# A change to a kernel

A Trainium2 kernel in Tile. Each change is traced through the code before it is run; then its result is given, and at the end why.

## The inputs

From the reference program:

~~~python
D_MODEL = 1024
BATCH = 1
SEQ = 1024
DEPTH = 1
CTX_LEN = 256
GRID_W = 64
D_MIX = D_MODEL
D_ATTN = D_MIX // 2
D_CONV = D_MIX - D_ATTN
HEAD_DIM = 64
N_Q_HEADS = D_ATTN // HEAD_DIM
N_KV_HEADS = 2
GROUP = N_Q_HEADS // N_KV_HEADS
ROPE_AXIS_DIM = HEAD_DIM // 2
ROPE_THETA = 10000.0
Q_BLOCK = 128
CONV_WIDTH = 31
CONV_PAD = (CONV_WIDTH - 1) // 2
EPS = 1e-6
Q_LO, Q_HI = 0, D_ATTN
K_LO, K_HI = Q_HI, Q_HI + N_KV_HEADS * HEAD_DIM
V_LO, V_HI = K_HI, K_HI + N_KV_HEADS * HEAD_DIM
ZA_LO, ZA_HI = V_HI, V_HI + D_ATTN
GLU_LO, GLU_HI = ZA_HI, ZA_HI + 2 * D_CONV
ZC_LO, ZC_HI = GLU_HI, GLU_HI + D_CONV
D_IN = ZC_HI
kernel_name = "hybrid_gqa_conformer_prefix_dit_layer"
_drawn_inputs = setup_inputs
def setup_inputs(seed: int = 0) -> dict:
    key = jax.random.key(seed)
    ks = jax.random.split(key, 20)
    nrm = jax.random.normal
    f32 = jnp.float32
    return {
        "x": nrm(ks[0], (BATCH, SEQ, D_MODEL), f32),
        "c": nrm(ks[1], (BATCH, D_MODEL), f32),
        "ctx": nrm(ks[2], (BATCH, CTX_LEN, D_MODEL), f32),
        "c_ctx": nrm(ks[3], (D_MODEL,), f32),
        "w_mod": nrm(ks[4], (DEPTH, D_MODEL, 3 * D_MODEL), f32) * D_MODEL ** -0.5,
        "b_mod": nrm(ks[5], (DEPTH, 3 * D_MODEL), f32) * 0.02,
        "norm_w": 1.0 + 0.05 * nrm(ks[6], (DEPTH, D_MODEL), f32),
        "w_in": nrm(ks[7], (DEPTH, D_MODEL, D_IN), f32) * D_MODEL ** -0.5,
        "q_norm_w": 1.0 + 0.05 * nrm(ks[8], (DEPTH, HEAD_DIM), f32),
        "k_norm_w": 1.0 + 0.05 * nrm(ks[9], (DEPTH, HEAD_DIM), f32),
        "conv_w": nrm(ks[10], (DEPTH, CONV_WIDTH, D_CONV), f32) * CONV_WIDTH ** -0.5,
        "conv_b": nrm(ks[11], (DEPTH, D_CONV), f32) * 0.02,
        "conv_ln_w": 1.0 + 0.05 * nrm(ks[12], (DEPTH, D_CONV), f32),
        "conv_ln_b": nrm(ks[13], (DEPTH, D_CONV), f32) * 0.02,
        "w_pw": nrm(ks[14], (DEPTH, D_CONV, D_CONV), f32) * D_CONV ** -0.5,
        "b_pw": nrm(ks[15], (DEPTH, D_CONV), f32) * 0.02,
        "w_out": nrm(ks[16], (DEPTH, D_MIX, D_MODEL), f32) * D_MIX ** -0.5,
    }
def setup_inputs(seed=0):
    import zlib
    import numpy as np
    out = dict(_drawn_inputs(seed))
    spreads = {}
    factors = {'ctx': 6.54,
     'b_mod': 3.93,
     'norm_w': 3.327,
     'q_norm_w': 8.0,
     'k_norm_w': 8.0,
     'conv_b': 8.0,
     'conv_ln_w': 4.802,
     'conv_ln_b': 8.0,
     'b_pw': 8.0}
    for name, (base, spread) in spreads.items():
        noise = np.random.default_rng([zlib.crc32(name.encode()), seed]).standard_normal(out[name].shape)
        drawn = base * np.exp(spread * noise) if base else spread * noise
        out[name] = __import__('jax').numpy.asarray(drawn.astype(out[name].dtype))
    for name, factor in factors.items():
        out[name] = (out[name] * factor).astype(out[name].dtype)
    return out
~~~

## The kernel

This version passes the check below.

~~~python
from contextlib import ExitStack
import numpy as np
import concourse.bass as bass
import concourse.tile as tile
from concourse import mybir
from concourse.masks import make_identity
F32 = mybir.dt.float32
F32R = mybir.dt.float32r
BF16 = mybir.dt.bfloat16
AF = mybir.ActivationFunctionType
ALU = mybir.AluOpType
AX = mybir.AxisListType
PSUM = bass.MemoryType.PSUM
DRAM = bass.MemoryType.DRAM
P = 128
D = 1024
S = 1024
CTX = 256
NK = 8
DH = 64
KEYS = S + CTX
NKT = KEYS // P
CW = 31
PAD = (CW - 1) // 2
EPS = 1e-6
Q0, K0, ZA0, A0, G0, ZC0 = 0, 512, 768, 1280, 1792, 2304
ORDER = {
    "qa00": 0.0, "qb00": 1.04, "ma00": 2.04, "mb00": 2.2, "mc00": 2.74, "ex00": 3.76, "qa01": 3.85, "qb01": 4.53,
    "ma01": 4.67, "qa10": 4.92, "mb01": 5.68, "mc01": 5.74, "ex01": 6.68, "ma10": 7.84, "qb10": 7.85, "tr00": 9.04,
    "hi00": 9.12, "mb10": 9.25, "mc10": 9.58, "qa11": 10.61, "tr01": 10.82, "lo00": 11.28, "ex10": 11.29,
    "ra01": 11.91, "ma11": 11.95, "qb11": 12.11, "mb11": 12.21, "tr02": 12.52, "ra02": 12.61, "tr03": 12.72,
    "mc11": 12.89, "ex11": 13.94, "tr04": 14.13, "hi01": 14.29, "ra03": 15.32, "hi02": 15.33, "rz0": 15.73,
    "lo01": 16.12, "hi04": 16.52, "tr10": 16.57, "lo04": 16.94, "hi10": 17.07, "lo10": 17.18, "tr11": 17.88,
    "tr12": 18.15, "lo02": 18.2, "ra11": 18.85, "ra12": 19.38, "hi11": 19.67, "tr13": 19.76, "pv00": 19.87,
    "hi12": 19.92, "pv01": 19.97, "gs0": 19.98, "tr14": 20.25, "hi03": 20.45, "ra13": 20.56, "lo03": 21.12,
    "hi14": 22.35, "lo14": 23.44, "pv02": 23.58, "pv03": 24.18, "lo11": 25.13, "pv04": 25.21, "ol0": 25.34,
    "lo12": 25.5, "ad0": 26.34, "hi13": 26.94, "pv10": 27.39, "pv11": 27.57, "lo13": 28.72, "rz1": 29.84,
    "pv12": 30.43, "pv13": 30.65, "gs1": 30.74, "pv14": 31.13, "ol1": 32.16, "gt": 32.99, "ad1": 33.15, "mu": 33.33,
    "mh": 35.48, "ml": 36.74,
}
PERIOD = 13.4
ORDER0 = "qa00"
QTAG = {1: "acc", 2: "t", 3: "acc"}
QP = (-2.0, -1.99), (3.9, 3.91), (7.09, 7.19)
QN = 1.32, 7.57, 8.5
QS = 6.0, 11.0, 13.45
QT = 4.0
TAP, AHEAD = 1.33, 3.0
NPT = 0, 5, 5, 5
MODE = "DRRRD"
TAIL = 15 * PERIOD
CLOSE = 14
LN = 21.19, 23.45, 23.51, 27.61, 30.37, 30.38
SILU = 24.23
FIN = [], [(0, 0)], [(0, 1)], [(0, 2), (1, 0), (1, 1)]
OA = 23.31, 25.5, 31.35
WP = 8
MODF = 3
TLO = ['dp', 'pp', 'pp', 'dd', 'dd', 'dd', 'pd', 'dd']
START = (
    "L0 X0 L1 Q0 C0 W0 X1 Q1 L2 D0 Q2 R2 R0 L3 L4 Q3 R3 S0 | R1 C1 P00 P10 U00 W1 Q5 D1 M00 Q6 Q7 Q4 U10 R5 R4 R6 "
    "P20 R7 C2 M10 T3 P01 P11 V D2 U01 M01 P21 U11 C3 L5 M11 T4 D3 U20 C4 T5 U21 M21 M20 D4 L6 P30 U30 M30 C5 S1 "
    "P31 D5 T6 U31 L7 M31 P40 P50 U40 P41 M40 U41 C6 T7 D6 U50 M41 C7 P60 P51 D7 U51 U60 M50 P61 U61 M60 M51 P70 "
    "U70 P71 M61 U71 M70 M71"
)
class Layer:
    def __init__(self, ctx, tc, a):
        self.tc, self.nc, self.a = tc, tc.nc, a
        pool = lambda name, **kw: ctx.enter_context(tc.tile_pool(name=name, **kw))
        self.cst = pool("cst", bufs=1)
        self.big = pool("big", bufs=34)
        self.e5 = pool("e5", bufs=4)
        self.wk = pool("wk", bufs=8)
        self.sm = pool("sm", bufs=6)
        self.dram = pool("dram", bufs=1, space=DRAM)
        self.conv_queue, self.tap_queue = [], []
        self.t_pe = self.t_dve = 0.0
    def b4(self, shape, name, dt=F32):
        return self.big.tile(shape, dt, tag="b", name=name)
    def w2(self, shape, name, dt=F32):
        return self.wk.tile(shape, dt, tag="w", name=name)
    def small(self, shape, name, tag, bufs=4):
        return self.sm.tile(shape, F32, tag=tag, name=name, bufs=bufs)
    def bank(self, tag, name, dt=F32):
        raise NotImplementedError
    def split(self, hi, lo, src, hi_on="act", lo_on="dve"):
        nc = self.nc
        if hi_on == "act":
            nc.scalar.activation(hi, src, AF.Copy)
        else:
            nc.vector.tensor_copy(out=hi, in_=src)
        eng = nc.gpsimd if lo_on[0] == "p" else nc.vector
        eng.tensor_sub(out=lo, in0=src, in1=hi.bitcast(F32))
    def rstd(self, out, ss, scale):
        nc = self.nc
        n = out.shape[1]
        nc.vector.tensor_scalar(out=out, in0=ss, scalar1=scale, scalar2=EPS, op0=ALU.mult, op1=ALU.add)
        nc.gpsimd.tensor_tensor(out=out, in0=out, in1=self.mhalf[:, 0:n], op=ALU.pow)
    def pace(self, pe, dve):
        self.t_pe += pe
        for _ in range(round(pe / 5)):
            if self.tap_queue:
                self.tap_queue.pop(0)[1]()
        while self.conv_queue and self.t_dve + TAP <= self.t_pe + AHEAD:
            self.conv_queue.pop(0)()
            self.t_dve += TAP
        self.t_dve = max(self.t_dve, self.t_pe) + dve
    def setup(self):
        nc, a, cst = self.nc, self.a, self.cst
        row = lambda ap, n: ap.rearrange("o (r f) -> (o r) f", f=P)[0:n]
        crow = self.w2([16, P], "crow")
        brow = self.w2([24, P], "brow")
        nc.sync.dma_start(out=crow[0:8], in_=row(a["c"], 8))
        nc.scalar.dma_start(out=crow[8:16], in_=a["c_ctx"].rearrange("(r f) -> r f", f=P))
        nc.scalar.dma_start(out=brow[0:16], in_=row(a["b_mod"], 16))
        nc.scalar.dma_start(out=brow[16:24], in_=row(a["norm_w"], 8))
        self.ident = ident = cst.tile([P, P], F32, name="ident")
        make_identity(nc, ident)
        self.identr = cst.tile([P, P], F32R, name="identr")
        nc.vector.tensor_copy(out=self.identr, in_=ident)
        self.mhalf = cst.tile([P, 16], F32, name="mhalf")
        nc.gpsimd.memset(self.mhalf, -0.5)
        self.ones = cst.tile([P, P], F32, name="ones")
        nc.gpsimd.memset(self.ones, 1.0)
        pc = self.bank("t", "pc")
        nc.tensor.transpose(out=pc[:, 0:16], in_=crow, identity=ident[0:16, 0:16])
        self.sc = sc = cst.tile([P, 16], F32, name="sc")
        nc.scalar.activation(sc, pc[:, 0:16], AF.Silu)
        self.chl = chl = cst.tile([P, NK, 4], F32R, name="chl")
        cv = chl.rearrange("p k (s w) -> p w s k", w=2)
        scv = sc.rearrange("p (s k) -> p s k", s=2)
        nc.vector.tensor_copy(out=cv[:, 0], in_=scv)
        nc.vector.tensor_sub(out=cv[:, 1], in0=scv, in1=cv[:, 0].bitcast(F32))
        pb = self.bank("t", "pb")
        nc.tensor.transpose(out=pb[:, 0:24], in_=brow, identity=ident[0:24, 0:24])
        self.bcol = bcol = cst.tile([P, 24], F32, name="bcol")
        nc.vector.tensor_copy(out=bcol[:, 0:8], in_=pb[:, 0:8])
        nc.vector.tensor_scalar(out=bcol[:, 8:16], in0=pb[:, 8:16], scalar1=1.0, scalar2=None, op0=ALU.add)
        nc.vector.tensor_copy(out=bcol[:, 16:24], in_=pb[:, 16:24])
        self.modc = cst.tile([P, NK, 4], F32, name="modc")
    def vectors(self):
        nc, a, cst = self.nc, self.a, self.cst
        row = lambda ap, n: ap.rearrange("o (r f) -> (o r) f", f=P)[0:n]
        vrow = self.w2([16, P], "vrow")
        cwrow = self.w2([CW, 512], "cwrow")
        for i, n in enumerate(("conv_b", "conv_ln_w", "conv_ln_b", "b_pw")):
            nc.sync.dma_start(out=vrow[4 * i:4 * i + 4], in_=row(a[n], 4))
        nc.sync.dma_start(out=cwrow, in_=a["conv_w"].rearrange("o w c -> (o w) c"))
        pw = self.bank("t", "pcw")
        for b in range(4):
            nc.tensor.transpose(out=pw[:, b * 32:b * 32 + CW], in_=cwrow[:, b * P:(b + 1) * P],
                                identity=self.ident[0:CW, 0:CW])
        nc.tensor.transpose(out=pw[:, 128:144], in_=vrow, identity=self.ident[0:16, 0:16])
        self.cw = cst.tile([P, 4, 32], F32, name="cw")
        nc.vector.tensor_copy(out=self.cw[:, :, 0:CW],
                              in_=pw[:, 0:128].rearrange("p (b w) -> p b w", w=32)[:, :, 0:CW])
        self.vcol = cst.tile([P, 16], F32, name="vcol")
        nc.vector.tensor_copy(out=self.vcol, in_=pw[:, 128:144])
    def tables(self):
        nc, a, cst = self.nc, self.a, self.cst
        wq = cst.tile([P, DH], F32, name="wq")
        self.wkn = wk = cst.tile([P, DH], F32, name="wkn")
        nc.sync.dma_start(out=wq, in_=a["q_norm_w"].partition_broadcast(P))
        nc.sync.dma_start(out=wk, in_=a["k_norm_w"].partition_broadcast(P))
        cs = self.b4([P, 2, 8, DH], "cs")
        nc.sync.dma_start(out=cs, in_=a["rope"].rearrange("s (t p) d -> p s t d", p=P))
        nc.vector.tensor_scalar(out=wq, in0=wq, scalar1=1.0 / 8.0, scalar2=None, op0=ALU.mult)
        self.tq = self.b4([P, 2, 8, DH], "tq")
        self.tk = self.b4([P, 2, 8, DH], "tk")
        for t, w in ((self.tk, wk), (self.tq, wq)):
            nc.gpsimd.tensor_mul(out=t.rearrange("p s t d -> p (s t) d"), in0=cs.rearrange("p s t d -> p (s t) d"),
                                 in1=w.unsqueeze(1).broadcast_to([P, 16, DH]))
    def w_stage(self, src, cols, name, h):
        st = self.b4([P, 4, 256], f"{name}s{h}")
        o = 0
        for c0, w in cols:
            self.nc.sync.dma_start(out=st[:, :, o:o + w],
                                   in_=src[h * 512:(h + 1) * 512, c0:c0 + w].rearrange("(k p) n -> p k n", p=P))
            o += w
        return st
    def w_split(self, st, name, **on):
        hi = self.b4([P, 4, 256], f"{name}h", F32R)
        lo = self.b4([P, 4, 256], f"{name}l", F32R)
        self.split(hi, lo, st, **on)
        return hi, lo
    def load_w(self, src, cols, name, **on):
        hl = []
        for h in range(2):
            st = self.w_stage(src, cols, name, h)
            hl.append(self.w_split(st, f"{name}{h}", **on))
        return [x[0] for x in hl], [x[1] for x in hl]
    def mod_load(self, j):
        nc = self.nc
        wm = self.a["w_mod"][0]
        cols = [(j * P, P), (D + j * P, P)]
        if j >= MODF:
            self.wms[j] = [self.w_stage(wm, cols, f"wm{j}", h) for h in range(2)]
            return
        self.wms[j] = []
        for h in range(2):
            st = self.e5.tile([P, 4, 256], F32, tag="e", name=f"wm{j}{h}")
            for i, (c0, w) in enumerate(cols):
                nc.sync.dma_start(out=st[:, :, i * P:(i + 1) * P],
                                  in_=wm[h * 512:(h + 1) * 512, c0:c0 + w].rearrange("(k p) n -> p k n", p=P))
            self.wms[j].append(st)
    def mod_split(self, j):
        hl = [self.w_split(st, f"wm{j}{h}", lo_on=TLO[j][h]) for h, st in enumerate(self.wms[j])]
        self.wms[j] = [x[0] for x in hl], [x[1] for x in hl]
    def mod_mm(self, j):
        nc = self.nc
        parts = j >= MODF
        n = 4 if parts else 2
        self.rows = rows = self.bank("m", f"mrow{j}")
        ws = self.wms.pop(j)
        scv = self.sc.rearrange("p (s k) -> p s k", s=2)
        for k in range(NK):
            for i, w in enumerate(ws if parts else (ws,)):
                nc.tensor.matmul(rows[0:n, 0:256], lhsT=self.chl[:, k, :] if parts else scv[:, :, k],
                                 rhs=w[k // 4][:, k % 4, :], start=k == 0 and i == 0,
                                 stop=k == NK - 1 and (i == 1 or not parts))
    def mod_cols(self, j):
        nc = self.nc
        parts = j >= MODF
        n = 4 if parts else 2
        rs = self.w2([4, 256], f"mrs{j}")
        nc.vector.tensor_copy(out=rs[0:n], in_=self.rows[0:n, 0:256])
        mc = self.bank("m", f"mcol{j}")
        for i in range(2):
            nc.tensor.transpose(out=mc[:, n * i:n * i + n], in_=rs[0:n, i * P:(i + 1) * P],
                                identity=self.ident[0:n, 0:n])
        if parts:
            mt = self.small([P, 4], f"mt{j}", "mt", 2)
            nc.vector.tensor_reduce(out=mt, in_=mc[:, 0:8].rearrange("p (a w) -> p a w", w=2), axis=AX.X, op=ALU.add)
        else:
            mt = mc
        c = self.bcol
        nc.vector.tensor_scalar(out=self.modc[:, j, 0:2], in0=mt[:, 0:2], scalar1=c[:, j:1 + j], scalar2=None,
                                op0=ALU.add)
        nc.vector.tensor_scalar(out=self.modc[:, j, 2:4], in0=mt[:, 2:4], scalar1=c[:, 8 + j:9 + j],
                                scalar2=c[:, 16 + j:17 + j], op0=ALU.add, op1=ALU.mult)
    def gate(self):
        nc, a = self.nc, self.a
        acc = self.b4([P, D], "gacc")
        ws = []
        def load(k):
            ws.append(self.b4([P, D], f"wg{k}"))
            nc.sync.dma_start(out=ws[k], in_=a["w_mod"][0, k * P:(k + 1) * P, 2 * D:3 * D])
        def add(k):
            if k == 0:
                nc.vector.tensor_scalar(out=acc, in0=ws[k], scalar1=self.sc[:, 0:1], scalar2=None, op0=ALU.mult)
            else:
                nc.vector.scalar_tensor_tensor(out=acc, in0=ws[k], scalar=self.sc[:, k:k + 1], in1=acc, op0=ALU.mult,
                                               op1=ALU.add)
        def total():
            self.gb = self.b4([P, D], "gb")
            nc.sync.dma_start(out=self.gb, in_=a["b_mod"][:, 2 * D:3 * D].partition_broadcast(P))
            for h in range(2):
                ps = self.bank("t", f"gps{h}")
                sl = slice(h * 512, (h + 1) * 512)
                nc.tensor.matmul(ps, lhsT=self.ones, rhs=acc[:, sl], start=True, stop=True)
                nc.vector.tensor_add(out=self.gb[:, sl], in0=ps, in1=self.gb[:, sl])
        return [lambda k=k: (load(k), add(k)) for k in range(NK)] + [total]
    def load_tokens(self, src, n, name):
        xs = []
        for t in range(n):
            x = self.b4([P, D], f"{name}{t}")
            self.nc.sync.dma_start(out=x, in_=src[t * P:(t + 1) * P, :])
            xs.append(x)
        return xs
    def norm_stats(self, x):
        junk = self.wk.tile([P, D], BF16, tag="w", name="junk")
        ss = self.small([P, 1], "ss", "ss")
        self.nc.scalar.activation(junk, x, AF.Square, accum_out=ss)
        r = self.small([P, 1], "rs", "rs")
        self.rstd(r, ss, 1.0 / D)
        return r
    def norm_tokens(self, xs):
        for x in xs:
            r = self.norm_stats(x)
            self.nc.vector.tensor_scalar(out=x, in0=x, scalar1=r, scalar2=None, op0=ALU.mult)
        return xs
    def turn_x(self, j, h):
        self.tp[j, h] = tp = self.bank("t", f"xt{j}{h}")
        for i in range(4):
            self.nc.tensor.transpose(out=tp[:, i * P:(i + 1) * P], in_=self.xs[h * 4 + i][:, j * P:(j + 1) * P],
                                     identity=self.ident)
    def make_u(self, j, h):
        if h == 0:
            self.uh.append(self.b4([P, S], f"uh{j}", F32R))
            self.ul.append(self.b4([P, S], f"ul{j}", F32R))
        u = self.w2([P, 512], f"u{j}{h}")
        self.nc.scalar.activation(u, self.tp[j, h], AF.Identity, bias=self.modc[:, j, 0:1], scale=self.modc[:, j, 2:3])
        sl = slice(h * 512, (h + 1) * 512)
        self.split(self.uh[j][:, sl], self.ul[j][:, sl], u, hi_on="dve", lo_on=("dve", "pool")[h])
    def make_uctx(self):
        nc = self.nc
        xs = self.norm_tokens(self.load_tokens(self.a["ctx"][0], 2, "cx"))
        self.ch, self.cl = [], []
        for h in range(2):
            hi = self.b4([P, 4, CTX], f"uch{h}", F32R)
            lo = self.b4([P, 4, CTX], f"ucl{h}", F32R)
            for jj in range(2):
                tp = self.bank("t", f"ct{h}{jj}")
                u = self.w2([P, 2, CTX], f"uc{h}{jj}")
                for i in range(2):
                    j = h * 4 + jj * 2 + i
                    for t in range(2):
                        nc.tensor.transpose(out=tp[:, i * CTX + t * P:i * CTX + (t + 1) * P],
                                            in_=xs[t][:, j * P:(j + 1) * P], identity=self.ident)
                    nc.scalar.activation(u[:, i], tp[:, i * CTX:(i + 1) * CTX], AF.Identity,
                                         bias=self.modc[:, j, 1:2], scale=self.modc[:, j, 3:4])
                sl = slice(jj * 2, jj * 2 + 2)
                self.split(hi[:, sl], lo[:, sl], u, hi_on="dve")
            self.ch.append(hi)
            self.cl.append(lo)
    def mm_T(self, acc, w, c, k, first, last, halves=(0, 1)):
        nc = self.nc
        hs, ls = w
        wh, wl = hs[k // 4][:, k % 4, c:c + P], ls[k // 4][:, k % 4, c:c + P]
        steps = [(wh, self.uh), (wh, self.ul), (wl, self.uh)]
        for i, (ww, uu) in enumerate(steps):
            for h in halves:
                nc.tensor.matmul(acc[h], lhsT=ww, rhs=uu[k][:, h * 512:(h + 1) * 512],
                                 start=first and i == 0, stop=last and i == 2)
    def proj_T(self, w, c, name):
        acc = [self.bank("acc", f"{name}{h}") for h in range(2)]
        for k in range(NK):
            self.mm_T(acc, w, c, k, k == 0, k == NK - 1)
        return acc
    def proj_tok(self, w, g, name, ctx=False, tag="acc"):
        acc = self.bank(tag, name)
        for t in range(2):
            self.mm_tok(acc, w, g, t, ctx)
        return acc.rearrange("p (t n) -> p t n", t=2)
    def mm_tok(self, acc, w, g, t, ctx=False):
        hs, ls = w
        for k in range(NK):
            if ctx:
                uh, ul = (u[k // 4][:, k % 4, t * P:(t + 1) * P] for u in (self.ch, self.cl))
            else:
                sl = slice((2 * g + t) * P, (2 * g + t + 1) * P)
                uh, ul = self.uh[k][:, sl], self.ul[k][:, sl]
            wh, wl = hs[k // 4][:, k % 4, :], ls[k // 4][:, k % 4, :]
            for i, (x, y) in enumerate(((uh, wh), (uh, wl), (ul, wh))):
                self.nc.tensor.matmul(acc[:, t * 256:(t + 1) * 256], lhsT=x, rhs=y, start=k == 0 and i == 0,
                                      stop=k == NK - 1 and i == 2)
    def glu(self, b, pa, pg):
        nc = self.nc
        up = self.e5.tile([P, S + 2 * PAD], F32, tag="e", name=f"up{b}")
        nc.gpsimd.memset(up[:, 0:PAD], 0.0)
        nc.gpsimd.memset(up[:, S + PAD:S + 2 * PAD], 0.0)
        for h in range(2):
            sg = self.w2([P, 512], f"sg{b}{h}")
            nc.scalar.activation(sg, pg[h], AF.Sigmoid)
            nc.vector.tensor_mul(out=up[:, PAD + h * 512:PAD + (h + 1) * 512], in0=pa[h], in1=sg)
        st = {}
        npt = NPT[b]
        cw, bias = self.cw[:, b], self.vcol[:, b:1 + b]
        def tap2(w):
            if w == CW - npt:
                st["y2"] = self.b4([P, S], f"yz{b}")
            for o in (0, 512):
                y2 = st["y2"][:, o:o + 512]
                if w == CW - npt:
                    nc.scalar.activation(y2, up[:, w + o:w + o + 512], AF.Identity, scale=cw[:, w:w + 1], bias=bias)
                else:
                    t = self.w2([P, 512], f"ct{b}{w}{o}")
                    nc.scalar.activation(t, up[:, w + o:w + o + 512], AF.Copy, scale=cw[:, w:w + 1])
                    nc.gpsimd.tensor_add(out=y2, in0=y2, in1=t)
        def tap(w):
            if w == 0:
                while self.tap_queue and self.tap_queue[0][0] == b:
                    self.tap_queue.pop(0)[1]()
                st["y"] = self.py.tile([P, S], F32, tag="y", name=f"yp{b}") if b < 3 else self.b4([P, S], f"y{b}")
            y = out = st["y"]
            last = w == CW - npt - 1
            if last and b < 3:
                out = self.b4([P, S], f"y{b}")
            if w == 0 and npt == 0:
                nc.vector.tensor_scalar(out=y, in0=up[:, 0:S], scalar1=cw[:, 0:1], scalar2=bias, op0=ALU.mult,
                                        op1=ALU.add)
            else:
                nc.vector.scalar_tensor_tensor(out=out, in0=up[:, w:w + S], scalar=cw[:, w:w + 1],
                                               in1=y if w else st["y2"], op0=ALU.mult, op1=ALU.add)
            if last:
                self.y.append(out)
        for w in range(CW - npt, CW):
            self.tap_queue.append((b, lambda w=w: tap2(w)))
        for w in range(CW - npt):
            self.conv_queue.append(lambda w=w: tap(w))
    def silu_zc(self, b, acc):
        nc = self.nc
        z = self.b4([P, S], f"zc{b}")
        for h in range(2):
            nc.scalar.activation(z[:, h * 512:(h + 1) * 512], acc[h], AF.Silu)
        nc.sync.dma_start(out=self.zc_d[:, b, :], in_=z)
    def ln_stats(self, g, t):
        nc = self.nc
        if t == 0:
            self.ns[g] = self.e5.tile([P, 2, 512], F32, tag="e", name=f"n{g}")
        tp = self.bank("t", f"yt{g}{t}")
        for b in range(4):
            nc.tensor.transpose(out=tp[:, b * P:(b + 1) * P],
                                in_=self.y[b][:, (2 * g + t) * P:(2 * g + t + 1) * P], identity=self.ident)
        n = self.ns[g][:, t]
        nc.scalar.activation(n, tp, AF.Copy)
        st = self.small([P, 6], "bst", "bst")
        nc.vector.bn_stats(out=st, in_=n)
        self.mv[g, t] = mv = self.small([P, 3], "bmv", "bmv")
        nc.vector.bn_aggr(out=mv[:, 0:2], in_=st)
        self.rstd(mv[:, 2:3], mv[:, 1:2], 1.0)
    def ln_norm(self, g):
        for t in range(2):
            n, mv = self.ns[g][:, t], self.mv[g, t]
            self.nc.vector.tensor_scalar(out=n, in0=n, scalar1=mv[:, 0:1], scalar2=mv[:, 2:3], op0=ALU.subtract,
                                         op1=ALU.mult)
    def ln_swish(self, g):
        nc = self.nc
        self.zcr[g] = self.b4([P, 4, 256], f"zcr{g}")
        nc.sync.dma_start(out=self.zcr[g], in_=self.zc_d[:, :, g * 256:(g + 1) * 256])
        sh = self.b4([P, 4, 256], f"sh{g}", F32R)
        sl = self.b4([P, 4, 256], f"sl{g}", F32R)
        for bb in range(2):
            tp = self.bank("t", f"nt{g}{bb}")
            s = self.w2([P, 2, 256], f"s{g}{bb}")
            for i in range(2):
                b = 2 * bb + i
                for t in range(2):
                    nc.tensor.transpose(out=tp[:, i * 256 + t * P:i * 256 + (t + 1) * P],
                                        in_=self.ns[g][:, t, b * P:(b + 1) * P], identity=self.ident)
                nc.scalar.activation(s[:, i], tp[:, i * 256:(i + 1) * 256], AF.Silu,
                                     bias=self.vcol[:, 8 + b:9 + b], scale=self.vcol[:, 4 + b:5 + b])
            self.split(sh[:, 2 * bb:2 * bb + 2], sl[:, 2 * bb:2 * bb + 2], s)
        self.s[g] = sh, sl
    def pointwise(self, g, wp):
        nc = self.nc
        sh, sl = self.s[g]
        hi = self.b4([P, 4, 256], f"mch{g}", F32R)
        lo = self.b4([P, 4, 256], f"mcl{g}", F32R)
        for ob in range(2):
            acc = self.pw_bank(g, ob)
            m = self.w2([P, 2, 256], f"m{g}{ob}")
            hi_w, lo_w = wp[ob]
            for i in range(2):
                o = acc[:, i * 256:(i + 1) * 256]
                for kb in range(4):
                    wh, wl = hi_w[:, kb, i * P:(i + 1) * P], lo_w[:, kb, i * P:(i + 1) * P]
                    for q, (x, y) in enumerate(((wh, sh), (wh, sl), (wl, sh))):
                        nc.tensor.matmul(o, lhsT=x, rhs=y[:, kb, :], start=kb == 0 and q == 0,
                                         stop=kb == 3 and q == 2)
                b = 2 * ob + i
                nc.vector.scalar_tensor_tensor(out=m[:, i], in0=o, scalar=self.vcol[:, 12 + b:13 + b],
                                               in1=self.zcr[g][:, b], op0=ALU.add, op1=ALU.mult)
            self.split(hi[:, 2 * ob:2 * ob + 2], lo[:, 2 * ob:2 * ob + 2], m)
        self.mc[g] = hi, lo
    def norm_rope(self, ps, nh, g, table, name):
        nc = self.nc
        n = 2 * nh
        w = n * DH
        pv = ps.rearrange("p t (h d) -> p t h d", d=DH)
        sq = self.w2([P, 2, nh, DH], f"{name}sq")
        nc.scalar.activation(sq, pv, AF.Square)
        ss = self.small([P, 16], "qss", "qss")[:, 0:n]
        nc.vector.tensor_reduce(out=ss, in_=sq.rearrange("p t h d -> p (t h) d"), axis=AX.X, op=ALU.add)
        r = self.small([P, 16], "qr", "qr")[:, 0:n]
        self.rstd(r, ss, 1.0 / DH)
        out = self.w2([P, n, DH], f"{name}o")
        if table is None:
            for t in range(2):
                nc.vector.tensor_mul(out=out[:, t * nh:(t + 1) * nh], in0=pv[:, t],
                                     in1=self.wkn.unsqueeze(1).broadcast_to([P, nh, DH]))
        else:
            t1 = self.w2([P, 2, nh, DH], f"{name}t1")
            t2 = self.w2([P, 2, nh, DH], f"{name}t2")
            for i, t in enumerate((t1, t2)):
                nc.vector.tensor_mul(out=t, in0=pv, in1=table[:, i, 2 * g:2 * g + 2, :].unsqueeze(2)
                                     .broadcast_to([P, 2, nh, DH]))
            ov, v1, v2 = (x.rearrange(s, s=2, e=16) for x, s in (
                (out, "p h (x s e) -> p s (h x) e"), (t1, "p t h (x s e) -> p s (t h x) e"),
                (t2, "p t h (x s e) -> p s (t h x) e")))
            for s in range(2):
                nc.gpsimd.tensor_add(out=ov[:, s], in0=v1[:, s], in1=v2[:, 1 - s])
        nc.gpsimd.tensor_mul(out=out, in0=out, in1=r.unsqueeze(2).broadcast_to([P, n, DH]))
        return out
    def kv(self, g, ps, ctx=False):
        nc = self.nc
        kt0 = 2 * g
        vs = ps[:, :, 128:256].rearrange("p t (h d) -> p t h d", d=DH)
        vd = self.v[:, kt0:kt0 + 2]
        nc.scalar.activation(vd[:, :, :, 0, :], vs, AF.Copy)
        nc.vector.tensor_sub(out=vd[:, :, :, 1, :], in0=vs, in1=vd[:, :, :, 0, :].bitcast(F32))
        k = self.norm_rope(ps[:, :, 0:128], 2, g, None if ctx else self.tk, f"k{g}")
        kd = self.b4([P, 4, 2, 2, DH], f"kd{g}", F32R)
        kb = k.unsqueeze(2).broadcast_to([P, 4, 2, DH])
        nc.scalar.activation(kd[:, :, 0], kb, AF.Copy)
        nc.vector.tensor_sub(out=kd[:, :, 1], in0=kb, in1=kd[:, :, 0].bitcast(F32))
        for kvh in range(2):
            tp = self.bank("t", f"kt{g}{kvh}", F32R)
            for w in range(2):
                for t in range(2):
                    nc.tensor.transpose(out=tp[:, w * 256 + t * P:w * 256 + (t + 1) * P],
                                        in_=kd[:, 2 * t + kvh, w].rearrange("p s d -> p (s d)"),
                                        identity=self.identr)
            nc.scalar.activation(self.kT[kvh][:, :, kt0 * P:(kt0 + 2) * P],
                                 tp.bitcast(F32).rearrange("p (w n) -> p w n", w=2), AF.Copy)
    def q(self, c, g, ps):
        return self.norm_rope(ps, 4, g, self.tq, f"q{c}{g}")
    def q_split(self, c, g, x):
        hl = self.b4([P, 8, 2, DH], f"hl{c}{g}", F32R)
        self.split(hl[:, :, 0], hl[:, :, 1], x)
        return hl
    def q_turn(self, c, g, hl, hp):
        nc = self.nc
        if hp == 0:
            self.qT[c].append(self.b4([P, 4, 256], f"qT{c}{g}", F32R))
        tp = self.bank("t", f"qt{c}{g}{hp}", F32R)
        for i in range(2):
            for t in range(2):
                nc.tensor.transpose(out=tp[:, i * 256 + t * P:i * 256 + (t + 1) * P],
                                    in_=hl[:, 4 * t + 2 * hp + i].rearrange("p s d -> p (s d)"),
                                    identity=self.identr)
        nc.scalar.activation(self.qT[c][g][:, 2 * hp:2 * hp + 2], tp.bitcast(F32).rearrange("p (w n) -> p w n", w=2),
                             AF.Copy)
    def silu_za(self, c, gp, accs):
        nc = self.nc
        z = self.b4([P, 4, 256], f"za{c}{gp}")
        for i, acc in enumerate(accs):
            nc.scalar.activation(z[:, 2 * i:2 * i + 2], acc, AF.Silu)
        nc.sync.dma_start(out=self.za_d[:, 4 * gp:4 * gp + 4, c * 256:(c + 1) * 256], in_=z)
    def op_q(self, u, t, part):
        nc, st = self.nc, self.st[u]
        g, h = u
        qt, kT = self.qT[h // 4][g], self.kT[h // 4]
        s0 = t * KEYS
        own = ((0, 512), (512, 512)) if t == 0 else ((256, 512), (768, 512))
        shared = ((1024, 256),) if t == 0 else ((0, 256),)
        before = [self.s_use[t], self.s_use[1 - t]] if part else [self.s_use[t]]
        for k0, n in shared if part else own:
            for w in range(2):
                mm = nc.tensor.matmul(self.s5[:, s0 + k0:s0 + k0 + n], lhsT=qt[:, h % 4, t * P:(t + 1) * P],
                                      rhs=kT[:, w, k0:k0 + n], start=w == 0, stop=w == 1)
                self.s_deps("PE", mm, [x for x in before if x])
        st["q", t, part] = mm.ins
    def s_deps(self, eng, ins, needs):
        tc = self.tc
        for x in needs:
            tc.add_manual_dep(ins.ins, x.name, self.sync_dep, reason="banks of s5")
        for e in ("PE", "DVE", "ACT"):
            if e != eng:
                tc.declare_no_dep(ins.ins, group="s5" + e, keep=needs, reason="other banks of s5")
        tc.add_to_no_dep_group("s5" + eng, ins.ins)
    def op_ma(self, u, t):
        st = self.st[u]
        st["nm", t] = nm = self.small([P, 3], "nm", "nm")
        r = self.nc.vector.reduce_max(out=nm[:, 0:1], in_=self.s5[:, 1536 * t:1536 * t + 1024], axis=AX.X, negate=True)
        self.s_deps("DVE", r, [st["q", t, 0]])
    def op_mb(self, u, t):
        st = self.st[u]
        r = self.nc.vector.reduce_max(out=st["nm", t][:, 1:2], in_=self.s5[:, 1024 + 256 * t:1280 + 256 * t],
                                      axis=AX.X, negate=True)
        self.s_deps("DVE", r, [st["q", t, 1]])
    def op_mc(self, u, t):
        nm = self.st[u]["nm", t]
        self.nc.vector.tensor_tensor(out=nm[:, 2:3], in0=nm[:, 0:1], in1=nm[:, 1:2], op=ALU.min)
    def op_ex(self, u, t):
        nc, st = self.nc, self.st[u]
        if "z" not in st:
            st["z"] = self.small([P, 2], "z", "z")
        st["e", t] = e = self.e5.tile([P, KEYS], F32, tag="e", name=f"e{u[0]}{u[1]}{t}")
        ex = nc.scalar.activation(e, self.s5[:, t * KEYS:(t + 1) * KEYS], AF.Exp, bias=st["nm", t][:, 2:3],
                                  accum_out=st["z"][:, t:t + 1])
        self.s_deps("ACT", ex, [st["q", t, 0], st["q", t, 1]])
        self.s_use[t] = ex.ins
    def op_tr(self, u, k):
        nc, st = self.nc, self.st[u]
        st["T", k] = tp = self.bank("t", f"pt{u[0]}{u[1]}{k}")
        for i in range(2):
            for t in range(2):
                nc.tensor.transpose(out=tp[:, i * 256 + t * P:i * 256 + (t + 1) * P],
                                    in_=st["e", t][:, (2 * k + i) * P:(2 * k + i + 1) * P], identity=self.ident)
    def op_ra(self, u, k):
        if MODE[k] == "D":
            return
        st = self.st[u]
        st["p", k] = self.b4([P, 2, 512], f"p{u[0]}{u[1]}{k}", F32R)
        st["raw", k] = raw = self.w2([P, 512], f"raw{u[0]}{u[1]}{k}")
        self.nc.scalar.activation(raw, st["T", k], AF.Copy)
        st["T", k] = raw
    def op_hi(self, u, k):
        nc, st = self.nc, self.st[u]
        if MODE[k] == "D":
            st["p", k] = p = self.b4([P, 2, 512], f"p{u[0]}{u[1]}{k}", F32R)
            nc.scalar.activation(p[:, 0], st["T", k], AF.Copy)
        else:
            nc.vector.tensor_copy(out=st["p", k][:, 0], in_=st["T", k])
    def op_lo(self, u, k):
        nc, st = self.nc, self.st[u]
        eng = nc.vector if MODE[k] == "D" else nc.gpsimd
        p = st["p", k]
        eng.tensor_sub(out=p[:, 1], in0=st["T", k], in1=p[:, 0].bitcast(F32))
    def op_pv(self, u, k):
        nc, st = self.nc, self.st[u]
        if k == 0:
            st["pv"] = self.pv_bank(u)
        for i in range(2):
            kt = 2 * k + i
            for j in range(2):
                nc.tensor.matmul(st["pv"][:, 0:256], lhsT=self.v[:, kt, u[1] // 4].rearrange("p w d -> p (w d)"),
                                 rhs=st["p", k][:, j, i * 256:(i + 1) * 256], start=kt == 0 and j == 0,
                                 stop=kt == 9 and j == 1)
    def op_rz(self, u):
        st = self.st[u]
        st["rz"] = self.small([P, 2], "rz", "rz")
        self.nc.vector.reciprocal(out=st["rz"], in_=st["z"])
    def op_gs(self, u):
        nc, st = self.nc, self.st[u]
        g, h = u
        if h % 2 == 0:
            self.gs = self.w2([P, 2, P], f"gs{g}{h}")
        st["gs"] = self.gs
        c = (h % 2) * DH
        nc.gpsimd.tensor_mul(out=self.gs[:, :, c:c + DH], in0=self.zas[g][:, :, h * DH:(h + 1) * DH],
                             in1=st["rz"].unsqueeze(2).broadcast_to([P, 2, DH]))
    def op_ol(self, u):
        nc, st = self.nc, self.st[u]
        rows = slice((u[1] % 2) * DH, (u[1] % 2 + 1) * DH)
        st["ol"] = self.w2([P, 256], f"ol{u[0]}{u[1]}")
        nc.scalar.activation(st["ol"][rows], st["pv"][DH:P, 0:256], AF.Copy)
    def op_ad(self, u):
        nc, st = self.nc, self.st[u]
        rows = slice((u[1] % 2) * DH, (u[1] % 2 + 1) * DH)
        if u[1] % 2 == 0:
            self.mm = self.w2([P, 256], f"mm{u[0]}{u[1]}")
        st["mm"] = self.mm
        nc.vector.tensor_add(out=self.mm[rows], in0=st["pv"][0:DH, 0:256], in1=st["ol"][rows])
    def op_gt(self, u):
        nc, st = self.nc, self.st[u]
        st["gt"] = tp = self.bank("t", f"gt{u[0]}{u[1]}")
        for t in range(2):
            nc.tensor.transpose(out=tp[:, t * P:(t + 1) * P], in_=st["gs"][:, t], identity=self.ident)
    def op_mu(self, u):
        st = self.st[u]
        st["m"] = self.w2([P, 256], f"ma{u[0]}{u[1]}")
        self.nc.vector.tensor_mul(out=st["m"], in0=st["gt"][:, 0:256], in1=st["mm"])
    def op_mh(self, u):
        g, h = u
        if h == 1:
            self.ma.append((self.b4([P, 4, 256], f"mah{g}", F32R), self.b4([P, 4, 256], f"mal{g}", F32R)))
        self.nc.scalar.activation(self.ma[g][0][:, h // 2], self.st[u]["m"], AF.Copy)
    def op_ml(self, u):
        g, h = u
        self.nc.gpsimd.tensor_sub(out=self.ma[g][1][:, h // 2], in0=self.st[u]["m"],
                                  in1=self.ma[g][0][:, h // 2].bitcast(F32))
    def attention(self, hooks):
        tc = self.tc
        units = [(g, h) for g in range(4) for h in range(8)]
        self.st = {u: {} for u in units}
        self.zas = []
        order = [(off + PERIOD * p, p, op) for op, off in ORDER.items() for p in range(len(units) // 2)]
        order += [(t, -1 - i, fn) for i, (t, fn) in enumerate(hooks)]
        with tc.manual_schedule():
            for _, p, op in sorted(order, key=lambda x: x[:2]):
                if p < 0:
                    op()
                    continue
                if op == ORDER0:
                    if p % 4 == 0:
                        g = p // 4
                        self.zas.append(self.b4([P, 2, 512], f"zar{g}"))
                        self.nc.sync.dma_start(out=self.zas[g], in_=self.za_d[:, 2 * g:2 * g + 2, :])
                name, args = op[:2], [int(x) for x in op[2:]]
                if name in ("gt", "mu", "mh", "ml"):
                    args = [1]
                u = units[2 * p + args[0]]
                if name in ("qa", "qb"):
                    self.op_q(u, args[1], int(name == "qb"))
                else:
                    getattr(self, "op_" + name)(u, *args[1:])
        self.st = {}
    def out_mm(self, n, g, w, half):
        hs, ls = w
        if half == 0:
            self.oacc[n, g] = self.bank("acc", f"o{n}{g}")
        mh, ml = (self.mc if half else self.ma)[g]
        for t in range(2):
            o = self.oacc[n, g][:, t * 256:(t + 1) * 256]
            for k in range(4):
                h, l = (m[:, k, t * P:(t + 1) * P] for m in (mh, ml))
                wh, wl = hs[half][:, k, :], ls[half][:, k, :]
                for i, (p, q) in enumerate(((h, wh), (h, wl), (l, wh))):
                    self.nc.tensor.matmul(o, lhsT=p, rhs=q, start=half == t == k == i == 0,
                                          stop=half == t == 1 and k == 3 and i == 2)
    def out_store(self, n, g):
        nc, a = self.nc, self.a
        c0 = n * 256
        if g % 2 == 0:
            self.xr[n] = self.b4([P, 4, 256], f"xr{n}{g}")
            nc.sync.dma_start(out=self.xr[n], in_=a["x"][0, g * 256:(g + 2) * 256, c0:c0 + 256].rearrange(
                "(t p) n -> p t n", p=P))
        r = self.w2([P, 2, 256], f"r{n}{g}")
        acc = self.oacc[n, g].rearrange("p (t n) -> p t n", t=2)
        for t0, t1 in [(0, 1), (1, 2)] if (n, g) == (3, 3) else [(0, 2)]:
            gb = self.gb[:, c0:c0 + 256].unsqueeze(1).broadcast_to([P, t1 - t0, 256])
            nc.vector.tensor_mul(out=r[:, t0:t1], in0=acc[:, t0:t1], in1=gb)
            nc.vector.tensor_add(out=r[:, t0:t1], in0=r[:, t0:t1],
                                 in1=self.xr[n][:, 2 * (g % 2) + t0:2 * (g % 2) + t1])
            rows = a["out"][0, g * 256 + t0 * P:g * 256 + t1 * P, c0:c0 + 256]
            nc.sync.dma_start(out=rows.rearrange("(t p) n -> p t n", p=P), in_=r[:, t0:t1])
    def run(self):
        tc, a = self.tc, self.a
        w_in, w_out, w_pw = a["w_in"][0], a["w_out"][0], a["w_pw"][0]
        self.uh, self.ul, self.y, self.ma, self.mc = [], [], [], [], {}
        self.qT = [[], []]
        self.zcr, self.ns, self.mv, self.s, self.oacc, self.xr = {}, {}, {}, {}, {}, {}
        self.zc_d = self.dram.tile([P, 4, S], F32, name="zc_d")
        self.za_d = self.dram.tile([P, 8, 512], F32, name="za_d")
        self.kT = [self.cst.tile([P, 2, KEYS], F32R, name=f"kT{i}") for i in range(2)]
        self.v = self.cst.tile([P, NKT, 2, 2, DH], F32R, name="v")
        psum = lambda name, bufs: tc.tile_pool(name=name, bufs=bufs, space=PSUM)
        with ExitStack() as ctx:
            pt = ctx.enter_context(psum("pt", 2))
            pools = {"t": pt}
            self.bank = lambda tag, name, dt=F32: pools[tag].tile([P, 512], dt, tag=tag, name=name)
            with psum("pa", 4) as pools["acc"]:
                with psum("pm", 2) as pools["m"]:
                    w = self.start(w_in)
                with psum("py", 1) as self.py:
                    wq, hl = self.project(w, w_in)
            pools["acc"] = pv = ctx.enter_context(psum("pv", 1))
            with ExitStack() as att:
                ps = att.enter_context(psum("ps", 1))
                self.s5 = ps.tile([P, 2 * KEYS], F32, tag="s5", name="s5")
                self.pv_bank = lambda u: pv.tile([P, 512], F32, tag="acc", name=f"pv{u[0]}{u[1]}")
                self.s_use = [None, None]
                self.sync_dep = mybir.DependencyInfo(mybir.DependencyClass.Sync, mybir.DependencyReason.DATA)
                hooks = []
                add = lambda t, fn: hooks.append((t, fn))
                acc = {}
                def proj(g, t):
                    if t == 0:
                        acc[g] = self.bank(QTAG[g], f"q1{g}")
                    self.mm_tok(acc[g], wq, g, t)
                for g in range(1, 4):
                    for t in range(2):
                        add(QP[g - 1][t], lambda g=g, t=t: proj(g, t))
                    add(QN[g - 1], lambda g=g: hl.update({(1, g): self.q(1, g, acc[g].rearrange(
                        "p (t n) -> p t n", t=2))}))
                    add(QS[g - 1], lambda g=g: hl.update({(1, g): self.q_split(1, g, hl[1, g])}))
                for i, (c, g) in enumerate(((1, 0), (0, 1), (1, 1), (0, 2), (1, 2), (0, 3), (1, 3))):
                    for hp in range(2):
                        add((2 * i + hp) * PERIOD + QT, lambda c=c, g=g, hp=hp: self.q_turn(c, g, hl[c, g], hp))
                st, wt, src = {}, {}, {"wo0": (w_out, 0, 0), "wo1": (w_out, 0, 1), "wp0": (w_pw, 0, 0),
                                       "wp1": (w_pw, 256, 0)}
                def stage(n):
                    m, c, h = src[n]
                    st[n] = self.w_stage(m, [(c, 256)], n, h)
                    wt[n] = [self.b4([P, 4, 256], f"{n}{x}", F32R) for x in "hl"]
                def split(n, h):
                    hi, lo = (x[:, 2 * h:2 * h + 2] for x in wt[n])
                    self.split(hi, lo, st[n][:, 2 * h:2 * h + 2], hi_on="dve")
                for i, n in enumerate(src):
                    add((WP + 2 * i - 1) * PERIOD, lambda n=n: stage(n))
                    for h in range(2):
                        add((WP + 2 * i + h) * PERIOD, lambda n=n, h=h: split(n, h))
                nw = []
                def tail_pools():
                    att.close()
                    pools["acc"] = ctx.enter_context(psum("po", 4))
                    pw = ctx.enter_context(psum("pw", 1))
                    self.pw_bank = lambda g, ob: (pw, pv)[ob].tile([P, 512], F32, tag="acc", name=f"pw{g}{ob}")
                    nw.extend([list(x) for x in zip(wt["wo0"], wt["wo1"])])
                add(TAIL + CLOSE, tail_pools)
                steps = []
                for g in range(4):
                    steps += [lambda g=g: self.ln_stats(g, 0), lambda g=g: self.ln_stats(g, 1),
                              lambda g=g: self.ln_norm(g), lambda g=g: self.ln_swish(g)]
                for f, t in zip(steps, LN):
                    add(TAIL + t, f)
                add(TAIL + SILU, lambda: self.nc.scalar.activation(self.small([P, 1], "sj", "sj"), self.ones[:, 0:1],
                                                                   AF.Silu))
                for g, t in enumerate(OA):
                    add(TAIL + t, lambda g=g: self.out_mm(0, g, nw, 0))
                self.attention(hooks)
            ws, done = {0: nw}, []
            def finish(n, g):
                done.append((n, g))
                if n not in ws:
                    ws[n] = self.load_w(w_out, [(n * 256, 256)], f"wo{n}", lo_on="pool")
                if n or g >= len(OA):
                    self.out_mm(n, g, ws[n], 0)
                self.out_mm(n, g, ws[n], 1)
                self.out_store(n, g)
            ws[1] = self.load_w(w_out, [(256, 256)], "wo1", lo_on="pool")
            for g in range(4):
                for i in range(4 * g, 4 * g + 4):
                    if i >= len(LN):
                        steps[i]()
                self.pointwise(g, (wt["wp0"], wt["wp1"]))
                for x in FIN[g]:
                    finish(*x)
            for n in range(4):
                for g in range(4):
                    if (n, g) not in done:
                        finish(n, g)
                    if g == 0 and n < 3 and n + 1 not in ws:
                        ws[n + 1] = self.load_w(w_out, [((n + 1) * 256, 256)], f"wo{n + 1}", lo_on="pool")
    GLU = staticmethod(lambda b: [(A0 + b * P, P), (G0 + b * P, P)])
    def start(self, w_in):
        self.setup()
        x, wcol = self.a["x"][0], self.GLU(0)
        self.wms, self.xs, self.tp, st, w, r = {}, [None] * 8, {}, {}, ([], []), {}
        pa = [self.bank("acc", f"a0{h}") for h in range(2)]
        pg = [self.bank("acc", f"g0{h}") for h in range(2)]
        def tokens(h):
            self.xs[4 * h:4 * h + 4] = self.load_tokens(x[h * 512:(h + 1) * 512], 4, f"x{h}")
        def split(h):
            for part, t in zip(w, self.w_split(st[h], f"wglu0{h}")):
                part.append(t)
        def mm(j, h):
            self.mm_T(pg, w, P, j, j == 0, j == NK - 1, (h,))
            self.mm_T(pa, w, 0, j, j == 0, j == NK - 1, (h,))
        def scale(i):
            self.nc.vector.tensor_scalar(out=self.xs[i], in0=self.xs[i], scalar1=r.pop(i), scalar2=None, op0=ALU.mult)
        steps = {"L": self.mod_load, "X": tokens, "W": lambda h: st.update({h: self.w_stage(w_in, wcol, "wglu0", h)}),
                 "S": split, "T": self.mod_split, "C": self.mod_mm, "D": self.mod_cols,
                 "Q": lambda i: r.update({i: self.norm_stats(self.xs[i])}), "R": scale,
                 "P": self.turn_x, "V": self.vectors, "U": self.make_u, "M": mm}
        first, rest = START.split("|")
        with self.tc.manual_schedule():
            for step in first.split():
                steps[step[0]](*(int(i) for i in step[1:]))
        for step in rest.split():
            steps[step[0]](*(int(i) for i in step[1:]))
        return pa, pg
    def project(self, acc0, w_in):
        self.glu(0, *acc0)
        seq = [("glu", 1), ("kv", 0), ("glu", 2), ("zc", 0), ("glu", 3), ("zc", 1), ("za", 0), ("za", 1), ("q", 0),
               ("q", 1)]
        colsof = {"glu": self.GLU, "kv": lambda i: [(K0, 256)], "zc": lambda i: [(ZC0 + 256 * i, 256)],
                  "za": lambda i: [(ZA0 + 256 * i, 256)], "q": lambda i: [(Q0 + 256 * i, 256)]}
        load = lambda s: self.load_w(w_in, colsof[s[0]](s[1]), f"w{s[0]}{s[1]}", lo_on="pool")
        nw = load(seq[0])
        self.tables()
        hl = {}
        for i, (kind, b) in enumerate(seq):
            w, nw = nw, load(seq[i + 1]) if i + 1 < len(seq) else None
            if kind == "glu":
                pg = self.proj_T(w, P, f"g{b}")
                self.pace(10.3, 0)
                pa = self.proj_T(w, 0, f"a{b}")
                self.pace(10.3, 1.3)
                self.glu(b, pa, pg)
                if b == 1:
                    self.conv_queue += self.gate()
                    self.make_uctx()
                    self.pace(2.5, 5)
            elif kind == "kv":
                for g in range(5):
                    acc = self.proj_tok(w, g, f"kv{g}", ctx=g == 4)
                    self.pace(5.2, 2.3)
                    self.kv(g, acc, ctx=g == 4)
            elif kind == "zc":
                for j in range(2):
                    acc = self.proj_T(w, j * P, f"zc{b}{j}")
                    self.pace(10.3, 0)
                    self.silu_zc(2 * b + j, acc)
            elif kind == "za":
                for gp in range(2):
                    accs = []
                    for i2 in range(2):
                        accs.append(self.proj_tok(w, 2 * gp + i2, f"za{b}{gp}{i2}"))
                        self.pace(5.2, 0)
                    self.silu_za(b, gp, accs)
            elif kind == "q":
                for g in range(4 if b == 0 else 1):
                    acc = self.proj_tok(w, g, f"q{b}{g}", tag="t" if b else "acc")
                    self.pace(5.2, 2.5)
                    x = self.q(b, g, acc)
                    if b == g == 0:
                        x = self.q_split(0, 0, x)
                        for hp in range(2):
                            self.q_turn(0, 0, x, hp)
                    else:
                        hl[b, g] = self.q_split(b, g, x)
        for fn in self.conv_queue:
            fn()
        return w, hl
def rope_const():
    t = np.arange(S)
    freqs = (np.float32(10000.0) ** (-np.arange(0, 32, 2, dtype=np.float32) / np.float32(32))).astype(np.float32)
    ar = (t // 64).astype(np.float32)[:, None] * freqs[None, :]
    ac = (t % 64).astype(np.float32)[:, None] * freqs[None, :]
    cos = np.concatenate([np.cos(ar), np.cos(ar), np.cos(ac), np.cos(ac)], axis=1)
    sin = np.concatenate([np.sin(ar), -np.sin(ar), np.sin(ac), -np.sin(ac)], axis=1)
    return np.ascontiguousarray(np.stack([cos, sin]).astype(np.float32))
_INS = ["x", "c", "ctx", "c_ctx", "w_mod", "b_mod", "norm_w", "w_in", "q_norm_w", "k_norm_w", "conv_w", "conv_b",
        "conv_ln_w", "conv_ln_b", "w_pw", "b_pw", "w_out"]
def build(tc, aps):
    with ExitStack() as ctx:
        Layer(ctx, tc, aps).run()
def kernel(**inputs):
    import concourse.bacc as bacc
    from concourse.bass_utils import run_bass_kernel_spmd
    nc = bacc.Bacc("TRN2", target_bir_lowering=False, num_devices=1)
    arrays, aps = {}, {}
    host = {n: np.ascontiguousarray(np.asarray(inputs[n])) for n in _INS}
    host["rope"] = rope_const()
    for n, v in host.items():
        arrays[f"in_{n}"] = v
        aps[n] = nc.dram_tensor(f"in_{n}", v.shape, mybir.dt.from_np(v.dtype), kind="ExternalInput").ap()
    aps["out"] = nc.dram_tensor("out_0", (1, S, D), F32, kind="ExternalOutput").ap()
    with tile.TileContext(nc, schedule_with_timeline_sim=True) as tc:
        build(tc, aps)
    nc.finalize()
    res = run_bass_kernel_spmd(nc, [arrays], [0])
    return res.results[0]["out_0"]
~~~

## The check

Each version is built for the chip and then run in the instruction-level simulator with its race detector on. The run must end, and the outputs must be finite and agree with the reference within bounds. A version can fail by a data race, a semaphore race, a deadlock, NaN or inf, wrong values, a read of memory that it has not written, or a refusal by the build. The simulator fills memory that was never written with NaN and refuses most reads of bytes that still belong to an earlier tile. Tile gives a tile its slot at its first write; tiles of one tag take their slots in the order in which the code first writes them, while other ready work may be reordered; a deadlock over slots is found when the kernel is built.

## Change 1, to the kernel above

~~~diff
--- before.py
+++ after.py
@@ -118,6 +118,7 @@
         make_identity(nc, ident)
         self.identr = cst.tile([P, P], F32R, name="identr")
         nc.vector.tensor_copy(out=self.identr, in_=ident)
+        self.warm()
         self.mhalf = cst.tile([P, 16], F32, name="mhalf")
         nc.gpsimd.memset(self.mhalf, -0.5)
         self.ones = cst.tile([P, P], F32, name="ones")
@@ -138,6 +139,31 @@
         nc.vector.tensor_scalar(out=bcol[:, 8:16], in0=pb[:, 8:16], scalar1=1.0, scalar2=None, op0=ALU.add)
         nc.vector.tensor_copy(out=bcol[:, 16:24], in_=pb[:, 16:24])
         self.modc = cst.tile([P, NK, 4], F32, name="modc")
+    def warm(self):
+        nc, w = self.nc, self.identr
+        z = self.e5.tile([P, 512], F32R, tag="e", name="warm")
+        nc.vector.tensor_copy(out=z.rearrange("p (a b) -> p a b", a=4), in_=self.ident.unsqueeze(1).broadcast_to([P, 4, P]))
+        o = [self.bank("acc", f"warm{i}") for i in range(4)]
+        def mm(i, r0, r1, n, m=P):
+            nc.tensor.matmul(o[i][0:m, 0:n], lhsT=w[r0:r1, 0:m], rhs=z[r0:r1, 0:n], start=True, stop=True)
+        for i in range(8):
+            mm(i % 2, 0, P, 512)
+        for i in range(16):
+            mm(i % 2, 64 * (i % 2), 64 * (i % 2) + 64, 512)
+        for i in range(16):
+            mm(i % 4, 32 * (i % 4), 32 * (i % 4) + 32, 512)
+        for i in range(6):
+            mm(0, 0, P, 512)
+            mm(1, 0, 64, 512)
+            mm(2, 64, P, 512)
+        for i in range(6):
+            mm(i % 2, 0, 66, 512)
+        for i in range(12):
+            mm(i % 2, 0, P, (130, 66)[i % 2])
+        for i in range(12):
+            mm(i % 2, 64 * (i % 2), 64 * (i % 2) + 64, 256)
+        for i in range(6):
+            mm(i % 2, 0, P, 512, 64)
     def vectors(self):
         nc, a, cst = self.nc, self.a, self.cst
         row = lambda ap, n: ap.rearrange("o (r f) -> (o r) f", f=P)[0:n]
~~~

### Trace

1. The diff, hunk by hunk.
- Hunk 1: `self.warm()` is called in `setup`, after `identr` is written from `ident`.
- Hunk 2: new method `warm`. It adds `z` ([128, 512] F32R, pool `e5`, tag "e", 4 slots), written by one VectorE copy from a broadcast `ident`; four PSUM tiles `warm0..3` of tag "acc" (pool `pa`, 4 banks); and 8+16+16+18+6+12+12+6 = 94 matmuls with `lhsT` from `identr`, `rhs` from `z`, each `start=True, stop=True`. No semaphore is written by hand.

2. Does `self.bank("acc", ...)` exist at that point? `run` sets `self.bank`, opens `psum("pa", 4) as pools["acc"]`, then calls `self.start(w_in)`, whose first line is `self.setup()`. The pool is bound. PSUM total stays pt 2 + pa 4 + pm 2 = 8 banks, since tag "acc" already has four slots of [128, 512] fp32.

3. Who writes the operands before the first read? `ident` comes from `make_identity(nc, ident)`, `identr` from `nc.vector.tensor_copy(out=self.identr, in_=ident)`, both above the call. `z.rearrange("p (a b) -> p a b", a=4)` is [128, 4, 128], matching `broadcast_to([P, 4, P])`; all 512 columns of all 128 partitions are written. The partition dim stays dim 0; the zero step is on a source. The copy has one SBUF input, so it is not the two-input, different-quadrant instruction that can hang VectorE. Values are 0 and 1, so every product is finite.

4. Slots of tag "e". `z` needs 2048 bytes per partition; the tag is sized by `up` (1054 × 4 = 4216) and `e` (1280 × 4 = 5120), so no growth. First-write order becomes z, wm00, wm01 (L0), wm10, wm11 (L1), wm20, wm21 (L2). z, wm00, wm01, wm10 fill the four slots; wm11 waits for a release. `z` is released after matmul 94, which depends only on `identr`, `z` and the acc slots. Can it wait on something behind wm11? `setup` runs before `with self.tc.manual_schedule()`, and the warm matmuls need no DMA. The loads queued behind wm11 on the sync queue are delayed, not blocked. No cycle.

5. Slots of tag "acc". First writes: warm0, warm1 (loop 1, i = 0, 1), warm2, warm3 (loop 3, i = 2, 3): four tiles, four slots. `pa` and `pg` are first written at M00 and M01 in `mm_T` and take slots after the warm tiles release. The last warm writes: warm3 at loop 3, i = 15; warm2 at loop 4; warm0, warm1 at the last loop. None has a reader, so release depends on TensorE alone. Their code order precedes all of `pa`, `pg`, which closes the deadlock question.

6. Do leftover bits or data harm `pa`/`pg`? `mm_T` passes `start=first and i == 0` with `first = j == 0`, once for each half bank over 512 columns and 128 partitions. The Trainium skill, PSUM — Partial Sum Buffer, says the first flag clears the written-bits of the whole bank on the quadrants written and overwrites. The warm data is replaced.

7. Row slices of the operands. `w[r0:r1, 0:m]` and `z[r0:r1, 0:n]` start at the same partition in every call. Loop 2: i = 0 rows 0:64, i = 1 rows 64:128, i = 15 rows 64:128. Loop 3: starts 0, 32, 64, 96, 32 rows each. Loop 5: rows 0:66 from partition 0. The Trainium skill, TensorE: Matmul & The Clock Gate, allows tile positions at 0, 32, 64 and 96, taken from the operands' start partitions; outputs all start at partition 0. All starts match that list. Whether the builder accepts F32R at partition 96 or with 66 rows, the Trainium skill does not say; it stays a residual risk, not a finding. Column counts 512, 130, 66, 256 are even and within one bank; `m=64` gives `o[0:64, 0:512]` against `w[0:128, 0:64]`, consistent.

8. Two TensorE writes from different row tiles into one bank. The PSUM page warns that different row tiles of one tiling mode must not write the same bank together, and that this raises a collision. Two TensorE instructions have only queue order between them, so the bank map decides.
- Loop 2 (64-row tiles): even i rows 0:64 into warm0, odd i rows 64:128 into warm1. One row tile per bank.
- Loop 3 (32-row tiles): row tile i % 4 into warm(i % 4); i = 0 → rows 0:32 warm0, i = 7 → rows 96:128 warm3, i = 15 → rows 96:128 warm3. One row tile per bank.
- Loop 4: warm0 full, warm1 rows 0:64, warm2 rows 64:128, six times. One per bank.
- Loop 7: even rows 0:64 warm0, odd rows 64:128 warm1. Same as loop 2.
- Loops 1, 6, 8: all 128 rows; loop 5: rows 0:66 only.

9. Across loop borders, each bank's successive writers.
- warm0: full, 0:64, 0:32, full, 0:66, full, 0:64, full. Every neighbour pair overlaps in rows.
- warm1: full, 64:128 (loop 2, i = 15), then 32:64 (loop 3, i = 1), then 0:64 (loop 4), 0:66, full, 64:128, full. The pair 64:128 then 32:64 has disjoint rows on one bank, with one matmul (rows 0:32, warm0) between them.
- warm2: 64:96, then 64:128, overlapping. warm3: 96:128 only.
The one disjoint pair lies in two different tiling modes, 64-row and 32-row. The measured collision is stated for row tiles of one tiling mode, so the pair does not meet the stated condition. Within the 64-row mode, warm1 sees 64:128 (loop 2), 0:64 (loop 4), 64:128 (loop 7); between these lie full-array matmuls: `mm(0, 0, P, 512)` opens loop 4, and loop 6 is all full rows, with its i = 11 writing warm1 itself. A full-row matmul occupies every row group, and the TensorE page states that matmuls start and end in program order. The conflict is not shown, but the loop 2 to loop 3 border remains the nearest case.

10. Neighbours on other engines. No ScalarE or VectorE instruction touches warm0..3. The transposes into `pc` and `pb` use tag "t", other banks. The new VectorE copy reads `ident`, as the copy before it does, and writes a fresh tile; Tile tracks the edge to the matmuls.

11. Weighing. Operands are written, slots form no cycle, space is unchanged, and no output reads the warm tiles. Two possible faults remain: a build refusal of an F32R row slice (start 96, or 66 rows), met first if real but unsupported by any printed rule, and a bank conflict at warm1 between rows 64:128 and rows 32:64. The riskiest new access is that one; `mm(i % 4, 32 * (i % 4), 32 * (i % 4) + 32, 512)` keeps one row tile per bank within its mode, and the pair spans two modes. The forecast is a pass, with moderate confidence.

Verdict before the run: it passes the check (chance of passing: 57 in 100).

### Result

The version failed with a data race.

~~~text
PsumBankConflict: PSUM bank conflict (core 0): PE WRITE(warm1_102) and the earlier PE WRITE(warm1_102) both use PSUM bank 5, partitions 0-31, and nothing orders them: the earlier instruction is PE instruction #24 and engine PE is only synchronized with PE instructions through #0. PSUM collision: two Tensor Engine matmuls from different row tiles (stationary operands at SBUF partitions 64 and 0, tiling mode 64x128) write the same PSUM bank quadrant (partitions 0-127 and 0-127) without ordering. The PE array runs different row tiles of one tiling mode concurrently; on trn2 this is NRT error 1004 (PSUM_COLLISION) at 4 or more fp32 columns per matmul and silently wrong sums at 1-2 columns.
Prior Instruction I-128 :  PE Matmult out=[dt.float32@warm1_102_set:[[512, 128], [1, 512]]] in=[dt.float32r@warm_99_set+32768:[[512, 64], [1, 512]], dt.float32r@identr_97_set+8192:[[128, 64], [1, 128]]] start_tensor_calc=True stop_tensor_calc=True tile_size=(64, 128) tile_position=(64, 0) 
Current Instruction I-146 :  PE Matmult out=[dt.float32@warm1_102_set:[[512, 128], [1, 512]]] in=[dt.float32r@warm_99_set:[[512, 64], [1, 512]], dt.float32r@identr_97_set:[[128, 64], [1, 128]]] start_tensor_calc=True stop_tensor_calc=True tile_size=(64, 128) tile_position=(0, 0) 
~~~

## Trying a fix

The message names two 64-row matmuls into `warm1`. Instruction I-128 has tile_position=(64, 0) and I-146 has (0, 0), both with tile_size=(64, 128). I-128 is PE #24, the end of the second loop (i = 15). Sixteen matmuls of the third loop and `mm(0, 0, P, 512)` follow, so I-146 is `mm(1, 0, 64, 512)`, the line that sets the fault off. Step 9 saw this pair but took the full-row matmul between, which writes `warm0`, as separation; the check accepts no such order. The seventh loop's rows 64:128 into `warm1` repeat the slip in reverse. Every bank needs one row tile per tiling mode. Swapping the fourth loop's two banks cures both pairs in one place; changing the second and seventh loops would take two.

~~~diff
--- before.py
+++ after.py
@@ -155,6 +155,6 @@
         for i in range(6):
             mm(0, 0, P, 512)
-            mm(1, 0, 64, 512)
-            mm(2, 64, P, 512)
+            mm(2, 0, 64, 512)
+            mm(1, 64, P, 512)
         for i in range(6):
             mm(i % 2, 0, 66, 512)
~~~

In 64-row mode `warm0` now takes only rows 0:64, `warm1` only 64:128 and `warm2` only 0:64; in 32-row mode each bank already has one tile. Counts, slots and first writes stay. `warm2` now goes from rows 64:96 to 0:64, across two modes; the run let the like step 64:128 to 32:64 on `warm1` pass. The later loops, with 66 rows or `m=64`, were built, but their simulation is not shown, so a small risk remains. Chance of passing: 88 in 100.

The patched version passed the check.

The run confirms the swap cures the fault in the simulator; it was not run on a chip. Row order and all 94 matmuls stay, with no ordering added. That the seventh loop would "repeat the slip in reverse" was not shown: the first run stopped earlier, and full-row matmuls write `warm1` in between. "Every bank needs one row tile per tiling mode" is too strong: real synchronization would also serve.

## Why change 1 failed

The deciding rule is on the PSUM page that step 8 names: different row tiles may not access one bank at the same time, and software must synchronize them. Tile adds only queue order between two TensorE writes. Before the change, the banks of tag "acc" took full-row matmuls alone in this phase, so no two row tiles met there.

As the message puts it, row tiles of one tiling mode that run concurrently and write the same PSUM bank quadrant without ordering raise error 1004 on trn2 at 4 or more fp32 columns; that these two writes to `warm1` overlap on a chip is not shown.

The trace in hindsight. Step 9 listed the exact pair, "warm1 sees 64:128 (loop 2), 0:64 (loop 4)", and dismissed it with "matmuls start and end in program order". Starting and ending in order does not mean that one ends before a later one starts; that a full-row matmul separates them was assumed. Step 8 tabulated each loop alone, where one table over all loops shows `warm1` under both 64-row tiles.

Step 9's "The one disjoint pair" counted only neighbouring writes. Step 11 then ranked that cross-mode pair, 64:128 then 32:64, as riskiest. It was issued before the reported matmul without a report, and the patched version keeps it and passes. The other suspicion was unfounded: the F32R slices at partition 96 and with 66 rows stay in the patched version, which built and passed.

To carry over. When a change adds row-tiled matmuls, tabulate PSUM bank against row tile per tiling mode across all loops, not loop by loop. Two row tiles of one mode that write one bank quadrant need separate banks or quadrants, or real synchronization; the intervening matmuls, a full-row one into another bank included, did not count as ordering here.
